# A change to a kernel

A Trainium2 kernel in raw Bass. Each change is traced through the code before it is run; then its result is given, and at the end why.

## The inputs

From the reference program:

~~~python
D_MODEL = 1024
BATCH = 1
SEQ = 256
DEPTH = 2
MIX_WIDTH = D_MODEL
A_HEADS = 8
A_HEAD_DIM = 64
IDX_HEADS = 8
IDX_DIM = 64
TOPK_MAX = 256
Q_BLOCK = 128
B_HEADS = 4
B_KEY_DIM = 64
B_VAL_DIM = 128
GATE_RANK = 16
GATE_TAU = 16.0
CHUNK = 64
D_FF = 2816
N_EXPERTS = 8
TOP_K_EXPERTS = 2
MOE_BLOCK = 256
N_DENSE = (DEPTH + 1) // 2
N_MOE = DEPTH // 2
DN_ALPHA = (2 * DEPTH) ** 0.25
DN_BETA = (8 * DEPTH) ** -0.25
NORM_EPS = 1e-5
A_Q_W = A_HEADS * A_HEAD_DIM
A_K_W = A_HEAD_DIM
A_V_W = A_HEAD_DIM
I_Q_W = IDX_HEADS * IDX_DIM
I_K_W = IDX_DIM
I_W_W = IDX_HEADS
B_Q_W = B_HEADS * B_KEY_DIM
B_K_W = B_HEADS * B_KEY_DIM
B_V_W = B_HEADS * B_VAL_DIM
B_G_W = B_HEADS * B_VAL_DIM
B_A_W = GATE_RANK
SEG_WIDTHS = (A_Q_W, A_K_W, A_V_W, I_Q_W, I_K_W, I_W_W, B_Q_W, B_K_W, B_V_W, B_G_W, B_A_W)
VALUE_SEGS = (2, 8)
PROJ_WIDTH = A_Q_W + A_K_W + A_V_W + I_Q_W + I_K_W + I_W_W + B_Q_W + B_K_W + B_V_W + B_G_W + B_A_W
kernel_name = 'hybrid_dsa_gla_deepnorm_moe'
def setup_inputs(seed: int = 0) -> dict:
    key = jax.random.key(seed)
    ks = jax.random.split(key, 20)
    f32 = jnp.float32
    nrm = lambda k, shape: jax.random.normal(k, shape, f32)
    col_scale = jnp.concatenate([
        jnp.full((w,), DN_BETA if i in VALUE_SEGS else 1.0, f32) for i, w in enumerate(SEG_WIDTHS)])
    return {
        'x': nrm(ks[0], (BATCH, SEQ, D_MODEL)),
        'c': nrm(ks[1], (BATCH, D_MODEL)),
        'w_in': nrm(ks[2], (DEPTH, D_MODEL, PROJ_WIDTH)) * (D_MODEL ** -0.5) * col_scale,
        'w_a2': nrm(ks[3], (DEPTH, GATE_RANK, B_HEADS * B_KEY_DIM)) * (GATE_RANK ** -0.5),
        'b_a': 0.1 * nrm(ks[4], (DEPTH, B_HEADS * B_KEY_DIM)),
        'gla_norm_g': 1.0 + 0.1 * nrm(ks[5], (DEPTH, B_VAL_DIM)),
        'w_out': nrm(ks[6], (DEPTH, MIX_WIDTH, D_MODEL)) * (MIX_WIDTH ** -0.5) * DN_BETA,
        'w_mod': nrm(ks[7], (DEPTH, D_MODEL, 6 * D_MODEL)) * (D_MODEL ** -0.5) * 0.1,
        'b_mod': 0.01 * nrm(ks[8], (DEPTH, 6 * D_MODEL)),
        'ln_g': 1.0 + 0.1 * nrm(ks[9], (DEPTH, 2, D_MODEL)),
        'ln_b': 0.02 * nrm(ks[10], (DEPTH, 2, D_MODEL)),
        'ffn_w_gate': nrm(ks[11], (N_DENSE, D_MODEL, D_FF)) * (D_MODEL ** -0.5),
        'ffn_w_up': nrm(ks[12], (N_DENSE, D_MODEL, D_FF)) * (D_MODEL ** -0.5),
        'ffn_w_down': nrm(ks[13], (N_DENSE, D_FF, D_MODEL)) * (D_FF ** -0.5) * DN_BETA,
        'w_router': nrm(ks[14], (N_MOE, D_MODEL, N_EXPERTS)) * (D_MODEL ** -0.5),
        'b_router': 0.01 * nrm(ks[15], (N_MOE, N_EXPERTS)),
        'moe_w_gate': nrm(ks[16], (N_MOE, N_EXPERTS, D_MODEL, D_FF)) * (D_MODEL ** -0.5),
        'moe_w_up': nrm(ks[17], (N_MOE, N_EXPERTS, D_MODEL, D_FF)) * (D_MODEL ** -0.5),
        'moe_w_down': nrm(ks[18], (N_MOE, N_EXPERTS, D_FF, D_MODEL)) * (D_FF ** -0.5) * DN_BETA,
    }
def setup_inputs(seed=0):
    import zlib
    import numpy as np
    out = dict(_drawn_inputs(seed))
    spreads = {}
    factors = {'b_a': 4.067, 'b_mod': 2.701, 'b_router': 21.744}
    for name, (base, spread) in spreads.items():
        noise = np.random.default_rng([zlib.crc32(name.encode()), seed]).standard_normal(out[name].shape)
        drawn = base * np.exp(spread * noise) if base else spread * noise
        out[name] = __import__('jax').numpy.asarray(drawn.astype(out[name].dtype))
    for name, factor in factors.items():
        out[name] = (out[name] * factor).astype(out[name].dtype)
    return out
~~~

## The kernel

This version passes the check below. Parts that the changes do not touch are left out, as marked.

~~~python
from contextlib import ExitStack
import concourse.bass as bass
from concourse import mybir
F32 = mybir.dt.float32
F32R = mybir.dt.float32r
I32 = mybir.dt.int32
ALU = mybir.AluOpType
ACT = mybir.ActivationFunctionType
AX = mybir.AxisListType
P = 128
D = 1024
KT = D // P
T = 256
TT = T // P
DEPTH = 2
# ... lines 16 to 23 left out
NE = 8
# ... lines 25 to 27 left out
WMAX = 1024
NRAW, NHIGH = 10, 5
GU_AT, DOWN_AT = (None, 0, 12, 24), (8, 20, 32)
PER_EXPERT, FIRST = 35, 8
PER_PAIR = 2 * PER_EXPERT
FREE = 4
LAST1, LAST2 = NE // 2 - 1, NE - 1
# ... lines 35 to 45 left out
W_IN_UNITS = [(IQ, 256), (IQ + 256, 256), (IK, 72), (AQ, 256), (AQ + 256, 256), (AK, 128), (BQ, 256),
              (BK, 256), (BA, RANK), (BV, 256), (BV + 256, 256), (BG, 256), (BG + 256, 256)]
NIN = len(W_IN_UNITS)
# ... lines 49 to 56 left out
def hybrid_decoder(nc, x, c, w_in, w_a2, b_a, gla_norm_g, w_out, w_mod, b_mod, ln_g, ln_b,
# ... lines 58 to 60 left out
    with ctx:
# ... lines 62 to 73 left out
        x_sb = place("x_sb", [P, TT, D])
# ... lines 75 to 77 left out
        hfull = place("hfull", [P, KT, T])
        ycat_at = top[0]
        ycat = place("ycat", [P, TT, D])
        rows_at = top[0]
        g_row = place("g_row", [P, D])
# ... lines 83 to 89 left out
        ones = place("ones", [P, T])
# ... lines 91 to 94 left out
        ident = place("ident", [P, P])
# ... lines 96 to 103 left out
        modT = place("modT", [P, DEPTH * 48])
# ... lines 105 to 120 left out
        wr = place("wr", [P, KT, NE])
        br_row = place("br_row", [P, NE])
# ... lines 123 to 178 left out
        npass_f = place("npass_f", [P, 4])
        npass_i = place("npass_i", [P, 2], I32)
# ... lines 181 to 184 left out
        mod_acc = [place(f"mod_acc{i}", [P, D]) for i in range(2)]
        assert top[0] <= 229344, top[0]
        mod_ring = [[place(f"mod_row{l}{i}", [P, D], at=(ycat_at if i >= 2 else hfull_at if l else hidT_at) + 4 * D * (i % 2))
# ... lines 188 to 191 left out
        raw_w = [place(f"raw_w{i}", [P, 2, WMAX], at=raw_at[i]) for i in range(NRAW)]
        low_w = [place(f"low_w{i}", [P, 2, WMAX], F32R, at=raw_at[i]) for i in range(NRAW)]
        one_P = place("one_P", [P, TT, 2, P], F32R, at=over + 40 * 1024)
        high_w = [place(f"high_w{i}", [P, 2, WMAX], F32R, at=high_at[i]) for i in range(NHIGH)]
        heT_H = place("heT_H", [P, KT, P], F32R, at=hidT_at)
        heT_L = place("heT_L", [P, KT, P], F32R, at=hidT_at + 4096)
        he = place("he", [P, WMAX], at=hidT_at + 8192)
        score, dsel, prob, relu = [score0, score1], [dsel0, dsel1], [prob0, prob1], [relu_a, relu_b]
        xH0 = place("xH0", [P, D], F32R, at=rows_at)
        xH1 = place("xH1", [P, D], F32R, at=rows_at + 4096)
# ... lines 202 to 207 stand in the diff
            return tokens[:, 4 * i:4 * i + 4, :].rearrange("p a b -> p (a b)").rearrange("p (k n) -> p k n", k=KT)
        xgH = [half(hT_H, i) for i in range(2)]
        xgL = [half(hT_L, i) for i in range(2)]
        gate3_row = mod_acc[1]
        bank = [ctx.enter_context(nc.psum_tensor(f"bank{i}", [P, 512], F32)) for i in range(8)]
        s = {}
        for name in """const x_ld stage_ld stage2_ld small_ld rows_ld wa2_ld pads stageT cols_rd cact mod_sum row_rd mod_ps modT x_ln xT_ps hfull hT_H hT_L
            gdiag g_ps g_row wH wL proj evac idx_ps relu idxacc dve_chain act_chain pool_chain z_ps az decay
# ... lines 216 to 222 stand in the diff
        row_ld = [sem(f"s_row_ld{i}") for i in range(4)]
        w_ld = [sem(f"s_w_ld{i}") for i in range(2)]
        f_ld = {k: [sem(f"s_f_ld_{k}{i}") for i in range(2)] for k in "gud"}
        m_ld = [sem(f"s_m_ld{i}") for i in range(NRAW)]
# ... lines 227 to 255 left out
        def _(sp):
            for k in range(KT):
                sp.dma_start(mod_first[:, k, :], w_mod[0, k * P:(k + 1) * P, 0:2 * D]).then_inc(mod_ld[k], 16)
                if k >= KT - TT:
                    t = k - (KT - TT)
                    sp.dma_start(x_sb[:, t, :], x[0, t * P:(t + 1) * P, :]).then_inc(s["x_ld"], 16)
            def load_mod_rows(rows):
                for n in rows:
# ... lines 264 to 268 left out
                    if n == ROWS_L0:
                        sp.wait_ge(s["hT_L"], 4)
                        sp.wait_ge(s["g_ps"], 4)
                        sp.wait_ge(s["x_ln"], 2)
# ... lines 273 to 308 left out
            def slot_free(pr, n):
                if not isinstance(pr, int) or pr or n >= NRAW - FIRST:
                    sp.wait_ge(s["m_used"], pr * PER_PAIR + FIRST + n - NRAW + 1 + FREE)
            def load_gate_up(e, pr, n, c):
                f = slice(CHUNK_AT[c], CHUNK_AT[c] + CHUNK_W[c])
                for k in range(KT):
# ... lines 315 to 317 left out
                    sp.dma_start(raw_w[i][:, 0, 0:CHUNK_W[c]], mg[e, rows, f]).then_inc(m_ld[i], 16)
                    sp.dma_start(raw_w[i][:, 1, 0:CHUNK_W[c]], mu[e, rows, f]).then_inc(m_ld[i], 16)
# ... lines 320 to 343 left out
            sp.wait_ge(s["npass"], 1)
            npass = sp.value_load(npass_i[0:1, 0:1], min_val=1, max_val=2)
            n_last = sp.value_load(npass_i[0:1, 1:2], min_val=LAST1, max_val=LAST2)
# ... lines 347 to 351 left out
            for t in range(TT):
                sp.wait_ge(s["x_ln"], 7 + t)
                sp.dma_start(out[0, t * P:(t + 1) * P, :], x_sb[:, t, :]).then_inc(s["stored"], 16)
            sp.wait_ge(s["stored"], 16 * TT)
        @block.gpsimd
        def _(pool):
            n = [0]
            def link(ins):
                n[0] += 1
                ins.then_inc(s["pool_chain"], 1)
                pool.wait_ge(s["pool_chain"], n[0])
# ... lines 363 to 366 left out
            pool.dma_start(wr[:], w_router[0].rearrange("(k p) e -> p k e", p=P)).then_inc(s["small_ld"], 16)
            pool.dma_start(br_row[:], b_router[0:1, :].broadcast_to([P, NE])).then_inc(s["small_ld"], 16)
# ... lines 369 to 389 left out
            def load_rows(ph):
                l, k = ph // 2, ph % 2
                pool.dma_start(lng_row[:], ln_g[l, k:k + 1, :].broadcast_to([P, D])).then_inc(s["rows_ld"], 16)
                pool.dma_start(lnb_row[:], ln_b[l, k:k + 1, :].broadcast_to([P, D])).then_inc(s["rows_ld"], 16)
# ... lines 394 to 400 left out
            for l in range(DEPTH):
                if l:
                    pool.wait_ge(s["x_ln"], 4 * l)
# ... lines 404 to 406 left out
                pool.dma_start(gnorm[:], gla_norm_g[l:l + 1, :].broadcast_to([P, B_DV])).then_inc(s["wa2_ld"], 16)
# ... lines 408 to 417 left out
                pool.wait_ge(s["x_ln"], 4 * l + 2)
# ... lines 419 to 421 left out
            pool.wait_ge(s["xsplitL"], 2)
            pool.memset(ycat[:], 0.0).then_inc(s["m_acc"], 4)
# ... lines 424 to 427 left out
        def _(act):
            A = nc.scalar.activation
            n = [0]
            def link(ins):
                n[0] += 1
                ins.then_inc(s["act_chain"], 1)
                act.wait_ge(s["act_chain"], n[0])
            act.wait_ge(s["cols_rd"], 1)
            A(c_act[:], cols[:, 96:104], ACT.Silu).then_inc(s["cact"], 1)
            def conv_unit(l, u):
# ... lines 438 to 443 left out
                if u in (U_IKW, U_AKV):
# ... lines 445 to 447 left out
                    A(dst[:, :, 128:128 + w], src[:, :, 64:64 + w], ACT.Copy).then_inc(s["wH"], 1)
                else:
                    w = unit_src(l, u)[1]
                    A(dst[:, :, 0:w], src[:, :, 0:w], ACT.Copy).then_inc(s["wH"], 1)
# ... lines 452 to 482 left out
            def high_of_tokens(ph):
                for h in range(2):
                    act.wait_ge(s["hfull"], ph * KT + 4 * h + 4)
                    A(hT_H[:, 4 * h:4 * h + 4, :], hfull[:, 4 * h:4 * h + 4, :], ACT.Copy).then_inc(s["hT_H"], 1)
            def gate_row(ph, base=4, row=g_row):
                for h in range(2):
                    act.wait_ge(s["g_ps"], 2 * ph + h + 1)
                    A(row[:, h * 512:h * 512 + 512], bank[base + h][:], ACT.Copy).then_inc(s["g_row"], 1)
# ... lines 491 to 495 left out
            def mixer(l):
# ... lines 497 to 528 left out
                A(at_sb[:, 2, :], bank[2][:], ACT.Copy).then_inc(s["at_sb"], 1)
# ... lines 530 to 536 left out
                for t in range(TT):
# ... lines 538 to 542 left out
                    for g in range(2) if t == 0 else range(2, NG):
                        act.wait_ge(s["pt_ps"], l * NG + g + 1)
                        dst = pT0[:, 4 * g:4 * g + 4, :] if t == 0 else pT1[:, 4 * (g - 2):4 * (g - 2) + 4, :]
                        A(dst, bank[1 + g % 2][:].rearrange("p (a b) -> p a b", a=4), ACT.Copy).then_inc(s["pt_sb"], 1)
                for b in range(4):
                    act.wait_ge(s["yT_ps"], 4 * l + b + 1)
                    A(hT_H[:, 2 * b:2 * b + 2, :], bank[b][:].rearrange("p (a t) -> p a t", a=2), ACT.Copy)\
                        .then_inc(s["yT_H"], 1)
                for u in range(NIN + 2, NU):
# ... lines 552 to 557 stand in the diff
                    act.wait_ge(s["proj"], NU)
                elif q == 1:
                    act.wait_ge(s["yT_L"], 4)
                else:
                    act.wait_ge(s["f_gu"], 2 * (q - 1))
                for i, (k, raw) in enumerate((("g", raw_g), ("u", raw_u))):
                    act.wait_ge(f_ld[k][q % 2], 16 * (q // 2 + 1))
                    A(gu_H[q % 2][:, :, i * FC:(i + 1) * FC], raw[q % 2][:], ACT.Copy).then_inc(s["f_guH"], 1)
# ... lines 566 to 569 left out
            for q in range(STEPS + 1):
# ... lines 571 to 577 left out
                if q >= 1:
                    act.wait_ge(f_ld["d"][(q - 1) % 2], 16 * ((q - 1) // 2 + 1))
                    for j in range(2):
                        if q >= 2:
                            act.wait_ge(s["f_d"], 4 * (q - 1))
                        A(d_H[:, j, :], raw_d[(q - 1) % 2][:, j, :], ACT.Copy).then_inc(s["f_dH"], 1)
# ... lines 584 to 586 left out
                    A(hidT_H[:, 1], bank[7][:, 0:256].rearrange("p (a t) -> p a t", a=2), ACT.Copy).then_inc(s["f_tH"], 1)
                if q < STEPS:
# ... lines 589 to 595 left out
                    A(hidT_H[:, 0], bank[4][:, 0:256].rearrange("p (a t) -> p a t", a=2), ACT.Copy).then_inc(s["f_tH"], 1)
            mixer(1)
            def high(pr, n, w=WMAX, ends=False):
                g = FIRST + n
                if not isinstance(pr, int) or pr or g >= NHIGH:
                    act.wait_ge(s["m_used"], pr * PER_PAIR + g - NHIGH + 1 + FREE)
                act.wait_ge(m_ld[g % NRAW], pr * landed(g, g + PER_PAIR - NRAW, False) + landed(g % NRAW, g, ends))
                A(high_w[g % NHIGH][:, :, 0:w], raw_w[g % NRAW][:, :, 0:w], ACT.Copy).then_inc(s["m_high"], 1)
            def silu_chunk(pr, par, cc):
                E, w = pr * 2 + par, CHUNK_W[cc % 3] // 2
                act.wait_ge(s["m_used"], pr * PER_PAIR + (FIRST + par * PER_EXPERT + GU_AT[cc] + KT if cc else KT) + FREE)
# ... lines 607 to 617 left out
            def gathered(done, r, first=6):
                act.wait_ge(s["xg_ps"], done + r + 1)
                for b, part in ((first, hT_H), (first + 1, hT_L)):
                    last = A(part[:].rearrange("p a b -> p (a b)").rearrange("p (i k n) -> p i k n", i=2, k=KT)[:, :, 2 * r:2 * r + 2, :],
                             bank[b][:].rearrange("p (k i n) -> p i k n", k=2, i=2), ACT.Copy)
                last.then_inc(s["xg"], 1)
            def expert_rows(E, pr, n):
                act.wait_ge(s["m_used"], pr * PER_PAIR + FIRST + n + FREE)
                for h in range(2):
                    A(yH[:, h * 512:h * 512 + 512], bank[4 + h][:], ACT.Copy).then_inc(s["m_yH"], 1)
            def slots_of_tokens(E):
                act.wait_ge(s["m_st"], E + 1)
                A(one_S[:], bank[7][:, 0:T], ACT.Copy).then_inc(s["m_S"], 1)
            act.wait_ge(s["proj"], 2 * NU)
            for k in range(2):
# ... lines 633 to 642 stand in the diff
                gathered(0, r, 6 if r % 2 == 0 else 4)
            for k in range(3, 8):
                high(0, k - FIRST)
            silu_chunk(0, 0, 0)
# ... lines 647 to 673 left out
            act.wait_ge(s["npass"], 1)
            n_last = act.value_load(npass_i[0:1, 1:2], min_val=LAST1, max_val=LAST2)
# ... lines 676 to 685 left out
        def _(pe):
            mm = nc.tensor.matmul
            def transposed_tokens(src, signal):
                for b in range(4):
                    for i in range(2):
                        for t in range(TT):
                            kt = 2 * b + i
# ... lines 693 to 695 left out
            def gate_row(ph, diag, base=4):
                pe.wait_ge(s["gdiag"], ph + 1)
                for h in range(2):
                    mm(bank[base + h][:], ones[:, 0:P], diag[:, h * 512:(h + 1) * 512], start=True, stop=True)\
                        .then_inc(s["g_ps"], 1)
            pe.wait_ge(s["const"], 1)
            pe.wait_ge(s["stage_ld"], 48)
            nc.tensor.transpose(bank[7][:, 0:P], stage[:], ident[:]).then_inc(s["stageT"], 1)
# ... lines 704 to 712 left out
            sum_chunk(ycat[:, 1, :], bank[6][:, KT:2 * KT]).then_inc(s["mod_ps"], 1)
            pe.wait_ge(s["stage2_ld"], 32)
            nc.tensor.transpose(bank[7][:, 0:P], stage2[:], ident[:]).then_inc(s["stageT"], 1)
            def project(l, u):
# ... lines 717 to 719 left out
                if u == 0:
                    pe.wait_ge(s["hT_L"], 4 * l + 2)
                    if l:
                        pe.wait_ge(s["modT"], 11)
                elif 4 <= u < NIN:
                    pe.wait_ge(s["evac"], l * NIN + u - 3)
                    if l == 0 and u == U_BA + 4:
                        pe.wait_ge(s["modT"], 3)
                elif u == NIN:
                    pe.wait_ge(s["yT_L"], 4 * (l + 1))
                elif u == NIN + 1 and l == 0:
                    pe.wait_ge(s["modT"], 5)
                b = bank[4 + (u % 4 if u < NIN else u - NIN)]
                base = (u % 2) * 256
                if l == 0 and u == U_BA:
                    for a in (2, 3):
                        pe.wait_ge(s["row_rd"], (a - 1) * KT)
                        sum_chunk(mod_acc[a % 2], b[:, T + a * KT:T + (a + 1) * KT]).then_inc(s["mod_ps"], 1)
# ... lines 738 to 766 left out
            def mixer(l):
# ... lines 768 to 770 left out
                for u in range(NIN):
                    project(l, u)
                    if u == U_AQ0:
                        pe.wait_ge(s["evac"], l * NIN + 3)
                        head_products(l, iqT, ikP, 0, "relu", "idx_ps")
                    if u == U_BV0:
                        pe.wait_ge(s["evac"], l * NIN + 9)
# ... lines 778 to 796 left out
                pe.wait_ge(s["evac"], NIN * (l + 1))
# ... lines 798 to 810 left out
                for t in range(TT):
# ... lines 812 to 825 left out
                    for h in range(A_HEADS):
# ... lines 827 to 829 left out
                        else:
                            mm(bank[7][:, e], pT1[:, 2 * h, :], av[:, 0, :], start=True, stop=False)
                            last = mm(bank[7][:, e], pT1[:, 2 * h + 1, :], av[:, 1, :], start=False, stop=True)
                    last.then_inc(s["pv_ps"], 1)
                if l == 0:
                    pe.wait_ge(s["lg_sb"], NG)
                    for a in (4, 5):
                        pe.wait_ge(s["row_rd"], (a - 1) * KT)
                        sum_chunk(mod_acc[a % 2], bank[5][:, a * KT:(a + 1) * KT]).then_inc(s["mod_ps"], 1)
                pe.wait_ge(s["ycat"], l + 1)
                transposed_tokens(ycat, "yT_ps")
                for u in range(NIN, NU):
# ... lines 842 to 847 stand in the diff
                return last
            def hidden_transposes(t, b):
                for j in range(2):
                    last = nc.tensor.transpose(b[:, j * P:(j + 1) * P], hid[:, t, j * P:(j + 1) * P], ident[:])
                return last
            def down(t, j, y, first, last_of_all):
                for h in range(2):
                    cc = slice(h * 512, (h + 1) * 512)
# ... lines 856 to 863 left out
            pe.wait_ge(s["g_row"], 4)
            ybank = [[bank[2], bank[3]], [bank[5], bank[6]]]
            for q in range(STEPS + 1):
# ... lines 867 to 885 left out
                if q < STEPS:
                    pe.wait_ge(s["f_hid"], 2 * q + 1)
                    if q in MOD_AT_STEP:
                        a = MOD_AT_STEP[q]
                        pe.wait_ge(s["row_rd"], ROWS_L0 + (a + 1) * KT)
                        pe.wait_ge(s["f_tL"], 2 * q)
                        sum_chunk(mod_acc[a % 2], bank[4][:, T:T + KT]).then_inc(s["mod_ps"], 1)
                    hidden_transposes(0, bank[4]).then_inc(s["f_t"], 1)
            pe.wait_ge(s["row_rd"], len(MOD_ROWS))
# ... lines 895 to 914 stand in the diff
            mm(bank[7][:, 24:32], ones[:, 0:P], sel[:, 0, :], start=True, stop=False)
            mm(bank[7][:, 24:32], upper[:], sel[:, 1, :], start=False, stop=True)
            mm(bank[7][:, 32:40], ones[:, 0:P], sel[:, 0, :], start=True, stop=False)
            mm(bank[7][:, 32:40], ones[:, 0:P], sel[:, 1, :], start=False, stop=True).then_inc(s["rank_ps"], 1)
            def gather(r, first=6):
                for i in range(2):
                    kt = 2 * r + i
                    for o, part in ((bank[first], xH), (bank[first + 1], xL)):
                        for t in range(TT):
                            last = mm(o[:, i * 256:(i + 1) * 256], part[t][:, kt * P:(kt + 1) * P],
                                      one_P[:, t].rearrange("p i n -> p (i n)"), start=(t == 0), stop=(t == TT - 1))
                last.then_inc(s["xg_ps"], 1)
            def scatter(i, b):
# ... lines 928 to 930 left out
                mm(bank[b][:], one_S[:, tok], yL[:, cc], start=False, stop=True).then_inc(s["m_sc"], 1)
            def gate_up_tile(pr, n, k, c, i):
                w = CHUNK_W[c] // 2
                H, L = high_w[(FIRST + n) % NHIGH], low_w[(FIRST + n) % NRAW]
                pe.wait_ge(s["m_low"], pr * PER_PAIR + FIRST + n + 1)
# ... lines 936 to 941 left out
            def down_pairs(E, pr, n, c, pairing):
                pe.wait_ge(s["m_tL"], E * 6 + 2 * c + 2)
                for a in range(TILES[c] // 2):
                    if pairing:
                        if a == 0:
                            pe.wait_ge(s["m_acc"], E * 4 + 8)
                            pe.wait_ge(s["G"], pr + 2)
                        else:
                            pe.wait_ge(s["xg"], pr * 4 + 4 + a)
                        gather(a)
                    H, L = high_w[(FIRST + n + a) % NHIGH], low_w[(FIRST + n + a) % NRAW]
                    pe.wait_ge(s["m_low"], pr * PER_PAIR + FIRST + n + a + 1)
# ... lines 954 to 959 left out
            def hidden_tiles(E, cc):
                pe.wait_ge(s["m_hid"], E * 6 + 2 * cc + 2)
                for j in range(TILES[cc % 3]):
                    rows = he[:, (j // 2) * 256:(j // 2 + 1) * 256].rearrange("s (p j) -> s j p", j=2)[:, j % 2, :]
                    last = nc.tensor.transpose(bank[6 + j // 4][:, (j % 4) * P:(j % 4 + 1) * P], rows, ident[:])
# ... lines 965 to 967 left out
            def slot_transposes(E):
                pe.wait_ge(s["m_oS"], E + 1)
                for t in range(TT):
                    last = nc.tensor.transpose(bank[7][:, t * P:(t + 1) * P], one_G[:, t, :].bitcast(F32), ident[:])
# ... lines 972 to 978 stand in the diff
                gather(r, 6 if r % 2 == 0 else 4)
            n_last = pe.value_load(npass_i[0:1, 1:2], min_val=LAST1, max_val=LAST2)
            for k in range(KT):
                if k % 2 == 0:
                    pe.wait_ge(s["xg"], k // 2 + 1)
                gate_up_tile(0, k - FIRST, k, 0, 0)
            hidden_tiles(0, 0)
            def pe_expert(pr, par, final, ends):
                E = pr * 2 + par
                for cc in (1, 2, 3):
                    if cc < 3 or not ends:
                        if cc == 3 and par:
                            pe.wait_ge(s["xg"], pr * 4 + 8)
# ... lines 992 to 1007 left out
                    if cc < 3:
                        pe.wait_ge(s["m_acc"], E * 4 + 2 * cc + 4)
                        if pairing:
                            pe.wait_ge(s["xg"], pr * 4 + 8)
# ... lines 1012 to 1026 left out
        def _(dve):
            V = nc.vector
            n = [0]
            def link(ins):
                n[0] += 1
                ins.then_inc(s["dve_chain"], 1)
                dve.wait_ge(s["dve_chain"], n[0])
# ... lines 1034 to 1056 left out
            last.then_inc(s["modT"], 1)
            dve.wait_ge(s["modT"], 1)
            def gate_diag(ph, diag):
                g = modT[:, 48 * (ph // 2) + 16 + 24 * (ph % 2):48 * (ph // 2) + 24 + 24 * (ph % 2)]
                V.tensor_tensor(diag.rearrange("p (k t) -> p k t", k=KT), ident[:].unsqueeze(1).broadcast_to([P, KT, P]),
                                g.unsqueeze(2).broadcast_to([P, KT, P]), ALU.mult).then_inc(s["gdiag"], 1)
            def modulate(ph):
                base = 48 * (ph // 2) + 24 * (ph % 2)
                for kt in range(KT):
# ... lines 1066 to 1069 left out
                    dve.wait_ge(s["xT_ps"], 4 * ph + kt // 2 + 1)
                    V.tensor_scalar(hfull[:, kt, :], bank[kt // 2][:, (kt % 2) * T:(kt % 2 + 1) * T], scale, shift,
                                    ALU.mult, ALU.add).then_inc(s["hfull"], 1)
# ... lines 1073 to 1099 left out
            def low_unit(l, u):
# ... lines 1101 to 1103 left out
                if u in (U_IKW, U_AKV):
# ... lines 1105 to 1107 left out
                    V.tensor_tensor(L[:, :, 128:128 + w], src[:, :, 64:64 + w], H[:, :, 128:128 + w].bitcast(F32),
                                    ALU.subtract).then_inc(s["wL"], 1)
# ... lines 1110 to 1113 left out
            def layer_norm(ph, terms):
                dve.wait_ge(s["g_row"], 2 * ph + 2)
# ... lines 1116 to 1118 left out
                for t in range(TT):
                    terms(t)
                    link(V.scalar_tensor_tensor(out=ycat[:, t, :], in0=x_sb[:, t, :], scalar=ALPHA, in1=ycat[:, t, :],
                                                op0=ALU.mult, op1=ALU.add))
                    for h in range(2):
                        last = V.bn_stats(stats[:, t, h, :], ycat[:, t, h * 512:(h + 1) * 512])
# ... lines 1125 to 1135 stand in the diff
            def indexer(l):
                for k, (t, heads, keys) in enumerate(HEAD_GROUPS):
                    dve.wait_ge(s["relu"], l * NG + k + 1)
                    for i, h in enumerate(heads):
# ... lines 1140 to 1142 left out
                        else:
                            last = V.scalar_tensor_tensor(out=score[t][:], in0=src, scalar=iw[:, t, h:h + 1],
                                                          in1=score[t][:], op0=ALU.mult, op1=ALU.add)
# ... lines 1146 to 1158 left out
            def decay(l):
# ... lines 1160 to 1173 left out
                V.tensor_tensor(dec0[:].rearrange("p a (j b) -> p (a j) b", b=BLK), blocks,
                                mid.broadcast_to([P, 2 * T // BLK, BLK]), ALU.subtract).then_inc(s["decay"], 1)
# ... lines 1176 to 1181 left out
            def decay_products(l):
                dve.wait_ge(s["evac"], l * NIN + U_BK + 1)
# ... lines 1184 to 1196 left out
            def mixer(l):
# ... lines 1198 to 1201 left out
                for u in range(NIN + 2):
# ... lines 1203 to 1211 left out
                    if l == 0 and u == U_BA + 2:
                        dve.wait_ge(s["evac"], U_BA + 1)
                        for a in (2, 3):
                            conditioning(0, a, bank[4 + U_BA % 4][:, T + a * KT:T + (a + 1) * KT]).then_inc(s["modT"], 1)
                    if u == U_AQ1:
                        dve.wait_ge(s["evac"], l * NIN + 3)
# ... lines 1218 to 1226 left out
                for tb in range(2):
                    dve.wait_ge(s["at_ps"], 3 * l + tb + 1)
                    V.tensor_tensor(at_sb[:, tb, :].rearrange("p (h t) -> p h t", h=4),
                                    bank[tb][:].rearrange("p (h t) -> p h t", h=4),
                                    upper_eq[:].unsqueeze(1).broadcast_to([P, 4, P]), ALU.mult).then_inc(s["at_msk"], 1)
                for k, (t, heads, keys) in enumerate(HEAD_GROUPS):
# ... lines 1233 to 1238 left out
                    if k in (1, NG - 1):
                        dve.wait_ge(s["lg_sb"], l * NG + k + 1)
                        V.tensor_reduce(nmax[:, t, :], prob[t][:], AX.X, ALU.max, negate=True).then_inc(s["nmax"], 1)
                dve.wait_ge(s["evac"], l * NIN + NIN)
# ... lines 1243 to 1260 left out
                last.then_inc(s["ycat"], 1)
                if l == 0:
                    dve.wait_ge(s["mod_ps"], 5)
                    for a in (4, 5):
                        conditioning(0, a, bank[5][:, a * KT:(a + 1) * KT]).then_inc(s["modT"], 1)
                for b in range(4):
                    dve.wait_ge(s["yT_H"], 4 * l + b + 1)
                    k = slice(2 * b, 2 * b + 2)
                    V.tensor_tensor(hT_L[:, k, :], bank[b][:].rearrange("p (a t) -> p a t", a=2),
                                    hT_H[:, k, :].bitcast(F32), ALU.subtract).then_inc(s["yT_L"], 1)
                dve.wait_ge(s["modT"], 5 if l == 0 else 11)
                gate_diag(ph, prob0[:].rearrange("p h t -> p (h t)"))
# ... lines 1273 to 1283 stand in the diff
                def terms(t):
                    for v in range(4):
                        if t == 0:
                            dve.wait_ge(s["proj"], l * NU + NIN + v + 1)
                        cc = slice(v * 256, (v + 1) * 256)
                        last = V.tensor_tensor(ycat[:, t, cc], bank[4 + v][:, t * 256:(t + 1) * 256], g_row[:, cc], ALU.mult)
# ... lines 1290 to 1299 left out
            for q in range(STEPS + 1):
# ... lines 1301 to 1310 left out
                if q >= 1:
# ... lines 1312 to 1316 left out
                    V.tensor_tensor(hidT_L[:, 1], bank[7][:, 0:256].rearrange("p (a t) -> p a t", a=2),
                                    hidT_H[:, 1].bitcast(F32), ALU.subtract).then_inc(s["f_tL"], 1)
                if q < STEPS:
# ... lines 1320 to 1325 left out
                    if q in MOD_AT_STEP:
                        conditioning(1, MOD_AT_STEP[q], bank[4][:, T:T + KT]).then_inc(s["modT"], 1)
                    V.tensor_tensor(hidT_L[:, 0], bank[4][:, 0:256].rearrange("p (a t) -> p a t", a=2),
                                    hidT_H[:, 0].bitcast(F32), ALU.subtract).then_inc(s["f_tL"], 1)
            def dense_terms(t):
                dve.wait_ge(s["f_d"], 4 * STEPS - (2 if t == 0 else 0))
                for h in range(2):
                    cc = slice(h * 512, (h + 1) * 512)
                    last = V.tensor_tensor(ycat[:, t, cc], bank[(2, 5)[t] + h][:], g_row[:, cc], ALU.mult)
                link(last)
            dve.wait_ge(s["mod_ps"], 11)
# ... lines 1337 to 1343 stand in the diff
            rank, sel, rank_m = rt[7], rt[8], rt[9]
# ... lines 1345 to 1352 stand in the diff
                link(V.tensor_tensor(cand[:], cand[:], rev, ALU.mult))
                link(V.tensor_reduce(v2[:, 5, :], cand[:], AX.X, ALU.max))
                link(V.tensor_tensor(mark[:], cand[:], wide(v2[:, 5, :]), ALU.is_equal))
            first_highest(lg, v2[:, 0, :], oh1)
            link(V.scalar_tensor_tensor(out=lg2[:], in0=oh1[:], scalar=FILL, in1=lg[:], op0=ALU.mult, op1=ALU.add))
# ... lines 1358 to 1374 stand in the diff
            link(V.tensor_tensor(rank_m[:], rank[:], sel[:], ALU.mult))
# ... lines 1376 to 1385 stand in the diff
                last.then_inc(s[signal], 1)
            def pair_one_hot(col):
                for t in range(TT):
                    for i in range(2):
# ... lines 1390 to 1399 stand in the diff
            link(V.tensor_tensor(v2[:, 1, :], v2[:, 3, :], v2[:, 0, :], ALU.mult))
            V.tensor_tensor(tmp[:], oh1[:], wide(v2[:, 0, :]), ALU.mult)
            link(V.tensor_tensor(gate[:], oh2[:], wide(v2[:, 1, :]), ALU.mult))
# ... lines 1403 to 1413 stand in the diff
                    dve.wait_ge(s["m_silu"], E * 6 + 2 * cc + h + 1)
                    a = he[:, h * w:(h + 1) * w]
                    V.tensor_tensor(a, a, bank[2 + h][:, 0:w], ALU.mult).then_inc(s["m_hid"], 1)
            def low_hidden(pr, par, cc):
                E, nt = pr * 2 + par, TILES[cc % 3]
                for h in range(2):
                    dve.wait_ge(s["m_tH"], E * 6 + 2 * cc + h + 1)
                    n = min(4, nt - 4 * h)
                    V.tensor_tensor(heT_L[:, 4 * h:4 * h + n, :], bank[6 + h][:, 0:n * P].rearrange("p (a t) -> p a t", a=n),
                                    heT_H[:, 4 * h:4 * h + n, :].bitcast(F32), ALU.subtract).then_inc(s["m_tL"], 1)
            def expert_rows(E):
                for h in range(2):
                    dve.wait_ge(s["m_yH"], E * 2 + (h + 1))
                    cc = slice(h * 512, (h + 1) * 512)
                    V.tensor_tensor(yL[:, cc], bank[4 + h][:], yH[:, cc].bitcast(F32), ALU.subtract).then_inc(s["m_yL"], 1)
            def accumulate(E, quarters, banks):
                for i, b in zip(quarters, banks):
                    t, h = i // 2, i % 2
                    a = ycat[:, t, h * 512:(h + 1) * 512]
                    dve.wait_ge(s["m_sc"], E * 4 + (i + 1))
                    if i == 0:
# ... lines 1435 to 1442 stand in the diff
            for k in range(3):
                low(0, k)
            low_hidden(0, 0, 0)
# ... lines 1446 to 1473 left out
            dve.wait_ge(s["npass"], 1)
            n_last = dve.value_load(npass_i[0:1, 1:2], min_val=LAST1, max_val=LAST2)
# ... lines 1476 to 1479 left out
            dve.wait_ge(s["xg"], n_done * 2)
# ... lines 1481 to 1510 left out
~~~

## The check

Each version is built for the chip and then run in the instruction-level simulator with its race detector on. The run must end, and the outputs must be finite and agree with the reference within bounds. A version can fail by a data race, a semaphore race, a deadlock, NaN or inf, wrong values, a read of memory that it has not written, or a refusal by the build. The simulator fills memory that was never written with NaN and refuses most reads of bytes that still belong to an earlier tile. The race detector takes semaphore waits and drains, with what follows from them, as order. Queue order serves between TensorE's matmuls and transposes, except in the row-tile case below; on another engine it does not order a compute instruction's write after an earlier compute instruction's read, whatever the distance. It also counts as data races, when nothing orders them, two engines on one PSUM bank and 32-partition quadrant, reads included; two matmuls from different row tiles of one tiling mode into one bank and quadrant; and two Pool instructions in which different Q7 cores both read or both write the same 16 partitions, the cores being counted from each operand's start partition. A wait on an engine's compute instruction covers its earlier compute instructions. Most reads of SBUF or PSUM bytes last written under another tensor's name are refused, padding included.

## Change 1, to the kernel above

~~~diff
--- before.py
+++ after.py
@@ -202,6 +202,7 @@
         xL0 = place("xL0", [P, D], F32R, at=rows_at + 8192)
         xL1 = place("xL1", [P, D], F32R, at=hfull_at + 4096)
         xH, xL = [xH0, xH1], [xL0, xL1]
+        XB, XB_ORDER = ((4, 5), (6, 3)), ((0, 0), (1, 0), (1, 1), (0, 1))
         yH = place("yH", [P, D], F32R, at=hfull_at)
         yL = place("yL", [P, D], F32R, at=spare_at)
         def half(tokens, i):
@@ -216,7 +217,7 @@
             qe ke kx_e kfac_rd gla_in at_ps at_sb at_msk o_ps ssq rms lg_ps lg_sb nmax pexp pt_ps pt_sb pv_ps ycat
             yT_ps yT_H yT_L mv rstd x_n ln_cols stored
             f_guH f_guL f_gu f_silu f_hid f_t f_tH f_tL f_dH f_dL f_d
-            rt_ps lg8 expd sel rank_ps npass rdiag r_ps xmod xsplit xsplitL G xg_ps xg
+            rt_ps lg8 expd sel rank_ps npass counts lg_rd xb_ps xsplit xsplitL G xg_ps xg
             m_high m_low m_used m_silu m_hid m_t m_tH m_tL m_oS m_st m_S m_sc m_acc m_yH m_yL m_end""".split():
             s[name] = sem("s_" + name)
         mod_ld = [sem(f"s_mod_ld{i}") for i in range(KT)]
@@ -552,6 +553,8 @@
                     conv_unit(l, u)
                     if u == NIN + 2:
                         gate_row(2 * l, 0)
+                    if l and u == NIN + 3:
+                        gate_row(3, 2, gate3_row)
             mixer(0)
             def dense_conv_gu(q):
                 if q == 0:
@@ -633,10 +636,11 @@
                 high(0, k - FIRST)
             normalise(2)
             high(0, 2 - FIRST)
-            gate_row(3, 1, gate3_row)
-            for t in range(TT):
-                act.wait_ge(s["xmod"], t + 1)
-                A(xH[t][:], ycat[:, t, :], ACT.Copy).then_inc(s["xsplit"], 1)
+            for i, (t, h) in enumerate(XB_ORDER):
+                act.wait_ge(s["xb_ps"], i + 1)
+                if t:
+                    act.wait_ge(s["x_ln"], 6)
+                A(xH[t][:, h * 512:(h + 1) * 512], bank[XB[t][h]][:], ACT.Copy).then_inc(s["xsplit"], 1)
             act.wait_ge(s["lg8"], 1)
             A(v2[:, 3, :], v2[:, 2, :], ACT.Exp).then_inc(s["expd"], 1)
             for r in range(4):
@@ -842,6 +846,8 @@
                     project(l, u)
                     if u == NIN:
                         gate_row(2 * l, prob0[:].rearrange("p h t -> p (h t)"), 0)
+                    if l and u == NIN + 1:
+                        gate_row(3, mod_acc[0], 2)
             def gate_up(b, sH, sL, buf):
                 for kt in range(KT):
                     last = mm3(b[:], sH(kt), sL(kt), gu_H[buf][:, kt, :], gu_L[buf][:, kt, :], kt == 0, kt == KT - 1)
@@ -895,20 +901,21 @@
             sum_chunk(mod_acc[1], bank[4][:, T:T + KT]).then_inc(s["mod_ps"], 1)
             mixer(1)
             pe.wait_ge(s["x_n"], 6)
+            pe.wait_ge(s["g_row"], 2 * DEPTH * 2)
             transposed_tokens(ycat, "xT_ps")
-            pe.wait_ge(s["rdiag"], 2)
-            for i, b in enumerate((4, 5, 6, 3)):
-                if i == 3:
-                    pe.wait_ge(s["hfull"], 4 * KT)
-                mm(bank[b][:], ones[:, 0:P], mod_ring[0][i // 2][:, (i % 2) * 512:(i % 2 + 1) * 512],
-                   start=True, stop=True).then_inc(s["r_ps"], 1)
             pe.wait_ge(s["small_ld"], 32)
-            for t in range(TT):
-                for kt in range(KT):
-                    last = mm(bank[7][:, t * NE:(t + 1) * NE], hfull[:, kt, t * P:(t + 1) * P], wr[:, kt, :],
+            for kt in range(KT):
+                pe.wait_ge(s["hfull"], 3 * KT + kt + 1)
+                for t in range(TT):
+                    last = mm(bank[(7, 5)[t]][:, 0:NE], hfull[:, kt, t * P:(t + 1) * P], wr[:, kt, :],
                               start=(kt == 0), stop=(kt == KT - 1))
             last.then_inc(s["rt_ps"], 1)
-            gate_row(3, mod_acc[0], 1)
+            for i, (t, h) in enumerate(XB_ORDER):
+                if i == 3:
+                    pe.wait_ge(s["lg_rd"], 1)
+                for k in range(4):
+                    last = nc.tensor.transpose(bank[XB[t][h]][:, k * P:(k + 1) * P], hfull[:, 4 * h + k, t * P:(t + 1) * P], ident[:])
+                last.then_inc(s["xb_ps"], 1)
             pe.wait_ge(s["sel"], 1)
             sel = rt[8]
             mm(bank[7][:, 16:24], upper[:], sel[:, 0, :], start=True, stop=True)
@@ -972,7 +979,6 @@
                 last.then_inc(s["m_st"], 1)
             pe.wait_ge(s["G"], 1)
             pe.wait_ge(s["xsplitL"], 2)
-            pe.wait_ge(s["g_row"], 2 * DEPTH * 2)
             for r in range(4):
                 if r >= 2:
                     pe.wait_ge(s["xg"], r - 1)
@@ -1125,11 +1131,13 @@
                     link(last)
                     V.bn_aggr(mv[:, t, :], stats[:, t]).then_inc(s["mv"], 1)
                 if ph < 3:
+                    if ph == 2:
+                        norm_out(2, (0,))
                     modulate(ph + 1)
                     if ph < 2:
                         low_of_tokens(ph + 1)
-            def norm_out(ph):
-                for t in range(TT):
+            def norm_out(ph, ts=range(TT)):
+                for t in ts:
                     dve.wait_ge(s["x_n"], TT * ph + t + 1)
                     link(V.tensor_tensor(x_sb[:, t, :], ycat[:, t, :], lng_row[:], ALU.mult))
                     V.tensor_tensor(x_sb[:, t, :], x_sb[:, t, :], lnb_row[:], ALU.add).then_inc(s["x_ln"], 1)
@@ -1273,11 +1281,6 @@
                 if l == 0:
                     gate_diag(1, mod_acc[0][:])
                 else:
-                    for i, a in enumerate((4, 3)):
-                        V.tensor_tensor(mod_ring[0][i][:].rearrange("p (k t) -> p k t", k=KT),
-                                        ident[:].unsqueeze(1).broadcast_to([P, KT, P]),
-                                        modT[:, 48 + 8 * a:56 + 8 * a].unsqueeze(2).broadcast_to([P, KT, P]), ALU.mult)\
-                            .then_inc(s["rdiag"], 1)
                     gate_diag(3, mod_acc[0][:])
                 for u in range(NIN + 2, NU):
                     low_unit(l, u)
@@ -1337,7 +1340,7 @@
             conditioning(1, 5, bank[4][:, T:T + KT]).then_inc(s["modT"], 1)
             layer_norm(1, dense_terms)
             mixer(1)
-            norm_out(2)
+            norm_out(2, (1,))
             dve.wait_ge(s["rt_ps"], 1)
             dve.wait_ge(s["small_ld"], 32)
             lg, cand, oh1, lg2, oh2, tmp, gate = rt[0], rt[1], rt[2], rt[3], rt[4], rt[5], rt[6]
@@ -1345,8 +1348,10 @@
             def wide(v):
                 return v.unsqueeze(2).broadcast_to([P, TT, NE])
             rev = rev8[:].unsqueeze(1).broadcast_to([P, TT, NE])
-            link(V.tensor_tensor(lg[:], bank[7][:, 0:16].rearrange("p (t e) -> p t e", t=2),
-                                 br_row[:].unsqueeze(1).broadcast_to([P, TT, NE]), ALU.add))
+            for t in range(TT):
+                last = V.tensor_tensor(lg[:, t, :], bank[(7, 5)[t]][:, 0:NE], br_row[:], ALU.add)
+            last.then_inc(s["lg_rd"], 1)
+            dve.wait_ge(s["lg_rd"], 1)
             def first_highest(src, value, mark):
                 link(V.tensor_reduce(value, src[:], AX.X, ALU.max))
                 link(V.tensor_tensor(cand[:], src[:], wide(value), ALU.is_equal))
@@ -1358,17 +1363,17 @@
             first_highest(lg2, v2[:, 1, :], oh2)
             V.tensor_tensor(sel[:], oh1[:], oh2[:], ALU.add).then_inc(s["sel"], 1)
             V.tensor_tensor(v2[:, 2, :], v2[:, 1, :], v2[:, 0, :], ALU.subtract).then_inc(s["lg8"], 1)
-            dve.wait_ge(s["r_ps"], 4)
-            dve.wait_ge(s["x_ln"], 6)
-            for t in range(TT):
-                for i, b in enumerate((4, 5)):
-                    cc = slice(i * 512, (i + 1) * 512)
-                    last = V.tensor_tensor(ycat[:, t, cc], x_sb[:, t, cc], bank[b][:], ALU.mult)
-                link(last)
-                for i, b in enumerate((6, 3)):
-                    cc = slice(i * 512, (i + 1) * 512)
-                    last = V.tensor_tensor(ycat[:, t, cc], ycat[:, t, cc], bank[b][:], ALU.add)
-                last.then_inc(s["xmod"], 1)
+            def low(pr, n, w=WMAX):
+                g = FIRST + n
+                dve.wait_ge(s["m_high"], pr * PER_PAIR + g + 1)
+                V.tensor_tensor(low_w[g % NRAW][:, :, 0:w], raw_w[g % NRAW][:, :, 0:w], high_w[g % NHIGH][:, :, 0:w].bitcast(F32),
+                                ALU.subtract).then_inc(s["m_low"], 1)
+            def low_x(i):
+                t, h = XB_ORDER[i]
+                cc = slice(h * 512, (h + 1) * 512)
+                dve.wait_ge(s["xsplit"], i + 1)
+                return V.tensor_tensor(xL[t][:, cc], bank[XB[t][h]][:], xH[t][:, cc].bitcast(F32), ALU.subtract)
+            low_x(0)
             dve.wait_ge(s["sel"], 1)
             dve.wait_ge(s["rank_ps"], 1)
             link(V.tensor_scalar(rank[:], bank[7][:, 16:32].rearrange("p (t e) -> p t e", t=2), 1.0, None, ALU.add))
@@ -1376,10 +1381,7 @@
             link(V.memset(rank_tab[:], -1.0))
             V.tensor_scalar(rank_tab[:, :, 1:1 + NE], rank_m[:], -1.0, None, ALU.add)
             link(V.tensor_scalar(rank_tab[:, :, 1 + NE:1 + 2 * NE], rank_m[:], -1.0 - P, None, ALU.add))
-            link(V.tensor_reduce(npass_f[:, 0:1], bank[7][:, 32:40], AX.X, ALU.max))
-            link(V.tensor_scalar(npass_f[:, 1:2], npass_f[:, 0:1], float(P), 1.0, ALU.is_gt, ALU.add))
-            link(V.tensor_scalar(npass_f[:, 2:3], npass_f[:, 1:2], NE / 2.0, -1.0, ALU.mult, ALU.add))
-            V.tensor_copy(npass_i[:], npass_f[:, 1:3]).then_inc(s["npass"], 1)
+            V.tensor_reduce(npass_f[:, 0:1], bank[7][:, 32:40], AX.X, ALU.max).then_inc(s["counts"], 1)
             def one_hot(col, signal):
                 for t in range(TT):
                     last = V.tensor_scalar(one_G[:, t, :], slot_id[:], rank_tab[:, t, bass.ds(col, 1)], None, ALU.is_equal)
@@ -1390,10 +1392,15 @@
                         last = V.tensor_scalar(one_P[:, t, i, :], slot_id[:], rank_tab[:, t, bass.ds(col + i, 1)], None, ALU.is_equal)
                 last.then_inc(s["G"], 1)
             pair_one_hot(1)
-            for t in range(TT):
-                dve.wait_ge(s["xsplit"], t + 1)
-                last = V.tensor_tensor(xL[t][:], ycat[:, t, :], xH[t][:].bitcast(F32), ALU.subtract)
-                last.then_inc(s["xsplitL"], 1)
+            for i in range(1, 4):
+                last = low_x(i)
+            last.then_inc(s["xsplitL"], 2)
+            for k in range(3):
+                low(0, k - FIRST)
+            dve.wait_ge(s["counts"], 1)
+            link(V.tensor_scalar(npass_f[:, 1:2], npass_f[:, 0:1], float(P), 1.0, ALU.is_gt, ALU.add))
+            link(V.tensor_scalar(npass_f[:, 2:3], npass_f[:, 1:2], NE / 2.0, -1.0, ALU.mult, ALU.add))
+            V.tensor_copy(npass_i[:], npass_f[:, 1:3]).then_inc(s["npass"], 1)
             dve.wait_ge(s["expd"], 1)
             link(V.tensor_scalar(v2[:, 4, :], v2[:, 3, :], 1.0, None, ALU.add))
             link(V.reciprocal(v2[:, 0, :], v2[:, 4, :]))
@@ -1403,11 +1410,6 @@
             link(V.memset(gate_tab[:], 0.0))
             for p in range(2):
                 last = V.tensor_tensor(gate_tab[:, :, 1 + p * NE:1 + (p + 1) * NE], gate[:], tmp[:], ALU.add)
-            def low(pr, n, w=WMAX):
-                g = FIRST + n
-                dve.wait_ge(s["m_high"], pr * PER_PAIR + g + 1)
-                V.tensor_tensor(low_w[g % NRAW][:, :, 0:w], raw_w[g % NRAW][:, :, 0:w], high_w[g % NHIGH][:, :, 0:w].bitcast(F32),
-                                ALU.subtract).then_inc(s["m_low"], 1)
             def hidden_chunk(pr, par, cc):
                 E, w = pr * 2 + par, CHUNK_W[cc % 3] // 2
                 for h in range(2):
@@ -1435,8 +1437,6 @@
                         dve.wait_ge(s["m_acc"], E * 4 + 4)
                     V.scalar_tensor_tensor(out=a, in0=bank[b][:], scalar=gate_tab[:, t, bass.ds(E, 1)],
                                            in1=a, op0=ALU.mult, op1=ALU.add).then_inc(s["m_acc"], 1)
-            for k in range(3):
-                low(0, k - FIRST)
             for k in range(3, 8):
                 low(0, k - FIRST)
             hidden_chunk(0, 0, 0)
~~~

### Trace

1. Hunks in order.
   - XB maps (t,h) to banks: (0,0)=4, (0,1)=5, (1,0)=6, (1,1)=3. XB_ORDER visits banks 4, 6, 3, 5.
   - Semaphores `rdiag r_ps xmod` go; `counts lg_rd xb_ps` come.
   - ACT `gate_row(3, 2, gate3_row)` moves into mixer(1) at u=NIN+3, on banks 2 and 3.
   - ACT fills xH halves from PSUM; `xsplit` now reaches 4.
   - PE issues `gate_row(3, mod_acc[0], 2)` after project(NIN+1).
   - PE waits `g_row` 8 before xT. Router logits go to banks 7 and 5. Sixteen transposes of hfull fill the XB banks.
   - PE's later `g_row` wait before the gathers goes.
   - DVE `norm_out` splits by t; t=0 runs before modulate(3).
   - DVE rdiag products go; `lg` is read from two banks.
   - DVE xmod products go; `low` and `low_x` are defined early.
   - The npass chain moves after `low_x(1..3)` and `low(0, -8..-6)`, behind `counts`.
   - The old definition of `low` and its first three calls go from their later places.

2. Gate row 3. Are banks 2 and 3 free? They last held yT. PE `project` at u=NIN waits `yT_L` >= 8, and each DVE yT_L read follows the ACT yT_H read of the same bank. So both readers are done. `gdiag` reaches 4 when DVE issues gate_diag(3), ahead of low_unit(NIN+2), so PE's wait at NIN+1 is reachable. ACT waits `g_ps` 7 and 8, which come after gate_row(2)'s 5 and 6. ACT overwrites mod_acc[1], which PE read in `sum_chunk(mod_acc[1], ...)` before mixer(1); the `g_ps` wait covers that earlier PE instruction. Closed.

3. xT into banks 0 to 3. Could PE overwrite banks that ACT's gate copies still read? `pe.wait_ge(s["g_row"], 2 * DEPTH * 2)` is 8, which covers both gate rows. The removal of the same wait further down therefore loses nothing.

4. norm_out(2, (0,)). It waits `x_n` 5, and ACT normalise(2) can supply it because both `mv` increments precede it on DVE. `x_ln` goes to 5 here and to 6 after t=1, so `x_ln` 6 still means both. The rows_ld wait lies in lines left out; the old call followed `mixer(1)` with no printed wait, and nothing can be settled there.

5. Router. At kt=0 PE waits `hfull` 25, at kt=7, 32. Banks 7 and 5 were last read by DVE in `terms`, before any of those increments. Two accumulation groups are interleaved, but in different banks, so by the Trainium skill's PSUM page one `first_mm` cannot clear the other's bits. DVE modulate meanwhile reads banks 0 to 3 only. Closed.

6. XB transposes. Order is bank 4, 6, 3, then 5. Bank 3 was read by modulate at kt=6 and 7, and `hfull` 32 was waited for. Bank 5 holds logits for t=1, and i=3 waits `lg_rd` 1, raised by the second logit add. hfull and ident are both fp32, 4 x 128 columns fill exactly one bank. The values are the modulated tokens which the removed xmod products formed.

7. xH and xL aliases. xH0 lies on g_row, whose DVE readers precede `hfull`, hence `xb_ps`. For t=1 ACT waits `x_ln` 6, covering norm_out's reads of the rows region. xL0 is written by DVE in `low_x(0)`; a DVE write after a DVE read needs a wait, and `dve.wait_ge(s["lg_rd"], 1)` covers the earlier norm_out reads. xL1 lies at hfull_at+4096, i.e. kt 4 to 7 of hfull. Does low_x(1) overwrite hfull while PE still transposes it? `low_x(1)` follows `dve.wait_ge(s["rank_ps"], 1)`, and PE raises rank_ps after all sixteen transposes. Only low_x(0), into xL0, runs earlier. Closed.

8. Banks shared by ACT and DVE. `low_x(i)` waits `xsplit` i+1, after ACT's copy of that bank. PE gathers into 6, 7, 4, 5 wait `xsplitL` 2, raised by 2 on low_x(3), which covers the rest.

9. Deadlock. ACT's i=3 copy needs lg_rd; DVE gives it before low_x(0). low_x(0) needs xsplit 1 only. `low(0, k - FIRST)` for k=0..2 needs m_high 1 to 3, issued by ACT before the XB loop. No cycle in the printed lines.

10. The moved npass chain. Who reads npass_i? SP, ACT and DVE each have `wait_ge(s["npass"], 1)` before their value_load. PE has `n_last = pe.value_load(npass_i[0:1, 1:2], ...)` right after the gather loop, with no npass wait. What ordered it before? The old DVE wrote `V.tensor_copy(npass_i[:], ...)` before pair_one_hot, whose last instruction raises `G`; PE's `pe.wait_ge(s["G"], 1)` thus covered the copy.

11. In the new order DVE runs: tensor_reduce with `counts`, pair_one_hot (`G` 1), low_x(1..3) (`xsplitL` 2), three `low`, wait `counts`, two linked scalar ops, then the copy raising `npass`. PE's waits ahead of the load are `G` 1, `xsplitL` 2, and `xg` 1 and 2 at r=2 and r=3. G and xsplitL precede the copy in DVE order, so they order nothing after them.

12. Does `xg` carry an order? It comes from ACT `gathered(0, r, ...)`, which waits `xg_ps`; before it ACT waited xb_ps, x_ln 6, lg8. The expd increment is ACT's own. ACT's npass wait stands only after silu_chunk(0, 0, 0). So no chain leads from the npass copy to PE's value_load. PE's first m_low wait is in gate_up_tile, after the load, and its m_low 1 would not cover the copy either.

13. Timing makes it real. After xsplitL, DVE has three subtractions on 2048 fp32 elements, about 2.3 µs each at 1x, before the copy. PE needs two short gathers and their ACT copies to reach xg 2. The load can well come first and take bytes not yet written by this copy; whether an earlier write exists is in lines left out.

14. Weighing. Everything around the transposes, banks and aliases closes. The PE load of npass_i against the DVE copy lacks any order on every schedule, a SBUF read against a write. An unwritten-value read is a possible consequence that depends on timing; the unordered pair does not. The forecast is a data race on npass_i.

Verdict before the run: it fails with a data race (chance of passing: 5 in 100).

### Result

The version read memory that it had not written, or went out of bounds.

~~~text
RuntimeError: Attempt to read data for sbuf tensor npass_i_151 (id: 108) accessed memory that's uninitialized
~~~

## Trying a fix

Steps 10 to 13 found this: the refused read of `npass_i_151` (id 108) is PE's `value_load`, whose only cover, `G` 1, now precedes the moved copy. PE needs `npass` 1 itself. The wait belongs at the load, so the gathers keep their order; SP, ACT and DVE already wait.

~~~diff
--- before.py
+++ after.py
@@ -984,4 +984,5 @@
                     pe.wait_ge(s["xg"], r - 1)
                 gather(r, 6 if r % 2 == 0 else 4)
+            pe.wait_ge(s["npass"], 1)
             n_last = pe.value_load(npass_i[0:1, 1:2], min_val=LAST1, max_val=LAST2)
             for k in range(KT):
~~~

`npass` rises only when the copy into `npass_i` completes, so PE's load follows it. No cycle appears: the copy needs `m_high` 3, `xsplit` 4 and `counts`, none of which needs PE work behind the new wait. No count or space total changes. What remains is a fault hidden by the early stop, most likely around the earlier `norm_out(2, (0,))` and its row loads in left-out lines; the printed bank and alias orders hold. Chance of passing: 85 in 100.

The patched version passed the check.

The run confirms that one wait on `npass` ahead of the load is enough for the check; the patched version was not run on a chip. It cures the fault. PE gives up starting its first `gate_up_tile` calls before the copy, though nothing printed before `pe_expert` uses `n_last`, so the pair could stand lower. "only cover, `G` 1" is false: `xsplitL` 2 also followed the copy in the old order. The forecast's fault in left-out lines did not show.

## Why change 1 failed

The deciding rule comes from the code, with the Trainium skill's architecture page: engines run in parallel and synchronise only through semaphores. Before the change the copy stood ahead of both `pair_one_hot(1)` and the `xL` subtractions on the vector engine, so PE's waits for `G` 1 and `xsplitL` 2 each covered it. By that rule a chip is open to harm too: the load could take stale bytes as `n_last` (not run).

The trace in hindsight. Steps 10 to 13 reach the cause; step 14 goes wrong in the ranking: "The forecast is a data race on npass_i." It put the race ahead of the unwritten read without a check of which would be reported. Step 13 already had the timing: three subtractions of 2048 fp32 elements stand on the vector engine between `xsplitL` and the copy, against the gathers and two evacuations on the other side. That makes the early load the likely order, and the check as stated refuses a read of never-written memory.

Step 13 also left open whether an earlier write to `npass_i` exists; among the printed lines only the one `tensor_copy` writes it, and the message settles that nothing wrote it before the load.

Step 10 names `G` alone as the old cover; `xsplitL` 2 gave the same order.

To carry over. When a change moves a producer later on its queue, list every reader on other engines and each semaphore that covered it; a wait on a neighbouring signal such as `G` stops covering the write. If the reader runs first in the simulator and nothing else wrote the bytes, expect an unwritten read.
